# A change to a kernel

A Trainium2 kernel in Tile. Each change is traced through the code before it is run; then its result is given, and at the end why.

## The inputs

From the reference program:

~~~python
D_MODEL = 1024
BATCH = 1
SEQ = 1024
DEPTH = 1
NSA_HEADS = 8
NSA_KV_GROUPS = 2
NSA_HEAD_DIM = 64
CMP_BLOCK = 32
CMP_STRIDE = 16
CMP_HIDDEN = 128
SEL_BLOCK = 64
SEL_TOPK = 8
WINDOW = 512
Q_BLOCK = 128
GLA_HEADS = 4
GLA_DK = 64
GLA_DV = 128
GLA_CHUNK = 64
GLA_LOWRANK = 16
GLA_TAU = 16.0
D_FF = 2816
EPS = 1e-6
NEG_INF = -1e30
FORCE = 1e9
NSA_Q_W = NSA_HEADS * NSA_HEAD_DIM
NSA_KV_W = NSA_KV_GROUPS * NSA_HEAD_DIM
GLA_K_W = GLA_HEADS * GLA_DK
GLA_V_W = GLA_HEADS * GLA_DV
D_MIX = NSA_Q_W + GLA_V_W
IN_SPLITS = (NSA_Q_W, NSA_KV_W, NSA_KV_W, NSA_KV_W, NSA_KV_W, NSA_KV_W, NSA_KV_W, NSA_HEADS * 3, GLA_K_W, GLA_K_W, GLA_V_W, GLA_V_W, GLA_LOWRANK)
D_IN_PROJ = sum(IN_SPLITS)
kernel_name = 'nsa_gla_macaron_hybrid'
_drawn_inputs = setup_inputs
def setup_inputs(seed: int = 0) -> dict:
    key = jax.random.key(seed)
    ks = jax.random.split(key, 24)
    f32 = jnp.float32
    def nrm(k, shape, scale):
        return jax.random.normal(k, shape, f32) * scale
    def gain(k, n):
        return 1.0 + 0.02 * jax.random.normal(k, (DEPTH, n), f32)
    L = DEPTH
    return {
        'x': nrm(ks[0], (BATCH, SEQ, D_MODEL), 1.0),
        'ffn1_norm': gain(ks[1], D_MODEL),
        'ffn1_w_gate': nrm(ks[2], (L, D_MODEL, D_FF), D_MODEL ** -0.5),
        'ffn1_w_up': nrm(ks[3], (L, D_MODEL, D_FF), D_MODEL ** -0.5),
        'ffn1_w_down': nrm(ks[4], (L, D_FF, D_MODEL), D_FF ** -0.5),
        'mix_norm': gain(ks[5], D_MODEL),
        'w_in': nrm(ks[6], (L, D_MODEL, D_IN_PROJ), D_MODEL ** -0.5),
        'nsa_pe_k': nrm(ks[7], (L, CMP_BLOCK, NSA_HEAD_DIM), 0.02),
        'nsa_w1_k': nrm(ks[8], (L, CMP_BLOCK * NSA_HEAD_DIM, CMP_HIDDEN), (CMP_BLOCK * NSA_HEAD_DIM) ** -0.5),
        'nsa_w2_k': nrm(ks[9], (L, CMP_HIDDEN, NSA_HEAD_DIM), CMP_HIDDEN ** -0.5),
        'nsa_pe_v': nrm(ks[10], (L, CMP_BLOCK, NSA_HEAD_DIM), 0.02),
        'nsa_w1_v': nrm(ks[11], (L, CMP_BLOCK * NSA_HEAD_DIM, CMP_HIDDEN), (CMP_BLOCK * NSA_HEAD_DIM) ** -0.5),
        'nsa_w2_v': nrm(ks[12], (L, CMP_HIDDEN, NSA_HEAD_DIM), CMP_HIDDEN ** -0.5),
        'gla_w_a2': nrm(ks[13], (L, GLA_LOWRANK, GLA_K_W), GLA_LOWRANK ** -0.5),
        'gla_b_a': nrm(ks[14], (L, GLA_K_W), 0.1),
        'gla_norm': gain(ks[15], GLA_DV),
        'w_out': nrm(ks[16], (L, D_MIX, D_MODEL), D_MIX ** -0.5),
        'ffn2_norm': gain(ks[17], D_MODEL),
        'ffn2_w_gate': nrm(ks[18], (L, D_MODEL, D_FF), D_MODEL ** -0.5),
        'ffn2_w_up': nrm(ks[19], (L, D_MODEL, D_FF), D_MODEL ** -0.5),
        'ffn2_w_down': nrm(ks[20], (L, D_FF, D_MODEL), D_FF ** -0.5),
        'final_norm': 1.0 + 0.02 * jax.random.normal(ks[21], (D_MODEL,), f32),
    }
def setup_inputs(seed=0):
    import zlib
    import numpy as np
    out = dict(_drawn_inputs(seed))
    spreads = {}
    factors = {'ffn1_norm': 5.148,
     'mix_norm': 3.223,
     'nsa_pe_k': 200.0,
     'nsa_pe_v': 200.0,
     'gla_b_a': 3.404,
     'gla_norm': 21.069,
     'ffn2_norm': 29.276,
     'final_norm': 20.714}
    for name, (base, spread) in spreads.items():
        noise = np.random.default_rng([zlib.crc32(name.encode()), seed]).standard_normal(out[name].shape)
        drawn = base * np.exp(spread * noise) if base else spread * noise
        out[name] = __import__('jax').numpy.asarray(drawn.astype(out[name].dtype))
    for name, factor in factors.items():
        out[name] = (out[name] * factor).astype(out[name].dtype)
    return out
~~~

## The kernel

This version passes the check below. Parts that the changes do not touch are left out, as marked.

~~~python
from contextlib import ExitStack
import concourse.bass as bass
import concourse.tile as tile
from concourse import mybir
F32 = mybir.dt.float32
R32 = mybir.dt.float32r
BF = mybir.dt.bfloat16
I32 = mybir.dt.int32
AF = mybir.ActivationFunctionType
OP = mybir.AluOpType
AX = mybir.AxisListType
PSUM = bass.MemoryType.PSUM
D = 1024
T = 1024
KT = 8
FT = 22
EPS = 1e-6
NEG = -1e30
class Layer:
    def __init__(self, ctx, tc, ins, out, dbg):
        self.ctx, self.tc, self.nc = ctx, tc, tc.nc
        self.ins, self.out, self.dbg = ins, out, dbg
        nc = self.nc
        pool = lambda name, bufs=1, **kw: ctx.enter_context(tc.tile_pool(name=name, bufs=bufs, **kw))
        self.const = pool("const")
        self.ident = self.const.tile([128, 128], F32, name="ident")
        self.ones = self.const.tile([128, 1], F32, name="ones")
        self.gains = self.const.tile([128, 4, KT], F32, name="gains")
        self.mhalf = self.const.tile([128, 4], F32, name="mhalf")
        self.small = pool("small", 2)
        self.nt = pool("nt", 2)
        self.raw = pool("raw", 3)
        self.ps = pool("ps", 1, space=PSUM)
# ... lines 34 to 39 left out
        for _ in range(n):
# ... lines 41 to 51 left out
    def drain(self):
        while self.side:
            self.tick()
    def later(self, n):
        self.owed += n
    def weight(self, i):
        while self.wnext <= i:
            self.owed -= 1
            self.fetch()
        if any(w is self.wtile[i] for w, _ in self.wrest):
            self.settle()
        return self.wtile[i]
    def load_consts(self):
        nc = self.nc
        nc.vector.memset(self.ones, 1.0)
        nc.vector.memset(self.mhalf, -0.5)
        nc.gpsimd.dma_start(self.ident, self.ins["c_ident"])
        nc.gpsimd.dma_start(self.gains, self.ins["gains"])
        self.cg = self.const.tile([128, 256], F32, name="cg")
        nc.gpsimd.dma_start(self.cg, self.ins["c_gla"])
        self.gn = self.const.tile([128, 128], F32, name="gn")
        nc.gpsimd.dma_start(self.gn, self.ins["gla_norm"].to_broadcast([128, 128]))
    def open_inner(self, h=[]):
        self.inner = self.inner or ExitStack()
        pool = lambda name, bufs: self.inner.enter_context(self.tc.tile_pool(name=name, bufs=bufs))
        self.ring = [pool(f"w{i}", 2) for i in range(3)]
        hp = pool("hp", 1)
        return h + [hp.tile([128, 2, KT, 512], R32, name=f"h{i}") for i in range(len(h), 2)]
    def open_half(self):
        self.inner = ExitStack()
        hp = self.inner.enter_context(self.tc.tile_pool(name="h0p", bufs=1))
        return [hp.tile([128, 2, KT, 512], R32, name="h0")]
    def close_inner(self):
        self.inner.close()
        self.inner = None
    def pair(self):
        return self.ps.tile([128, 2, 512], F32, name="pair", tag="s", bufs=2)
    def one_bank(self, i):
        return self.ps.tile([128, 512], F32, name="bank", tag=f"b{i}")
    def bank(self):
        self.nbank += 1
        return self.one_bank(self.nbank % 3)
    def split(self, hi, lo, src):
        self.nc.scalar.activation(hi, src, AF.Copy)
        self.nc.vector.tensor_tensor(lo, src, hi.bitcast(F32), OP.subtract)
    def mm3(self, ps, w, x, first, last):
        mm = self.nc.tensor.matmul
        mm(ps, w[0], x[0], start=first, stop=False, skip_group_check=True)
        mm(ps, w[0], x[1], start=False, stop=False, skip_group_check=True)
        mm(ps, w[1], x[0], start=False, stop=last, skip_group_check=True)
    def weights(self, srcs):
        self.wsrc, self.wraw, self.wtile, self.wrest, self.wnext = list(srcs), {}, {}, [], 0
    def raws(self, i):
        for j in range(i, min(i + 3, len(self.wsrc))):
            if j not in self.wraw:
                self.wraw[j] = self.raw.tile([128, 1024], F32, name="raw", tag="raw")
                self.nc.sync.dma_start(self.wraw[j], self.wsrc[j])
    def fetch(self, n=1):
        for _ in range(n):
            i = self.wnext
            if i >= len(self.wsrc):
                return
            self.raws(i)
            w = self.ring[i % 6 // 2].tile([128, 2, 1024], R32, name="w", tag="w")
            self.settle()
            self.nc.scalar.activation(w[:, 0], self.wraw[i], AF.Copy)
            self.wrest.append((w, self.wraw[i]))
            self.wtile[i] = w
            self.wnext += 1
    def settle(self):
        for w, raw in self.wrest:
            self.nc.vector.tensor_tensor(w[:, 1], raw, w[:, 0].bitcast(F32), OP.subtract)
        self.wrest = []
    def squares(self, st, x, half, k, eng):
        nc = self.nc
        ts = slice(half * 512, half * 512 + 512)
        n = st["n"] = st.get("n", 0) + 1
        sq = self.nt.tile([128, 512], F32, name="acc", bufs=1) if n == 1 else self.nt.tile([128, 512], F32, name="sq")
        nc.scalar.activation(sq, x[:, k, ts], AF.Square)
        st.setdefault("sums", []).append(sq)
        if n > 2:
            acc, prev, _ = st["sums"]
            eng.tensor_tensor(acc, acc, prev, OP.add)
            del st["sums"][1]
    def rms(self, st):
        nc = self.nc
        ss = self.one_bank(3)[:, :4]
        for i, sq in enumerate(st["sums"]):
            for tt in range(4):
                nc.tensor.matmul(ss[:, tt:tt + 1], sq[:, tt * 128:tt * 128 + 128], self.ones,
                                 start=(i == 0 and tt == 0), stop=(i == 1 and tt == 3), skip_group_check=True)
        yield
        v = self.small.tile([128, 4], F32, name="v")
        nc.vector.tensor_scalar(v, ss, 1.0 / D, EPS, op0=OP.mult, op1=OP.add)
        r = self.small.tile([128, 4], F32, name="r")
# ... lines 147 to 150 left out
        for tt in range(4):
            nc.tensor.matmul(st["rb"][:, tt * 128:tt * 128 + 128], r[:, tt:tt + 1].to_broadcast([128, 128]),
                             self.ident, start=(tt == 0), stop=(tt == 3), skip_group_check=True)
        yield
    def norm(self, st, x, h, which, half):
# ... lines 156 to 161 left out
        for k in range(KT + 1):
            if rest:
                rest[0].tensor_tensor(*rest[1:], OP.subtract)
            if k < KT:
                hf = self.nt.tile([128, 512], F32, name="hf")
                nc.vector.scalar_tensor_tensor(hf, x[:, k, ts], self.gains[:, which, k:k + 1], st["rb"],
                                               op0=OP.mult, op1=OP.mult)
                nc.scalar.activation(h[half][:, 0, k], hf, AF.Copy)
                rest = (nc.vector if k % 2 else nc.gpsimd, h[half][:, 1, k], hf, h[half][:, 0, k].bitcast(F32))
            yield
    def ffn(self, x, h, w, post):
        nc, tc = self.nc, self.tc
        with ExitStack() as ctx:
            tmp = ctx.enter_context(tc.tile_pool(name="tmp", bufs=2))
            ap = ctx.enter_context(tc.tile_pool(name="ap", bufs=2))
            NC = FT // 2
            def gidx(c, j):
                return w + (4 * c if c < 2 else 6 * c - 2) + 2 * j
            def didx(c, j):
                return w + (6 * c + 8 if c < NC - 1 else 6 * NC - 2) + j
            def act(c, j, half, a):
                p = self.pair()
                t = tmp.tile([128, 512], F32, name="t")
# ... lines 185 to 195 left out
                self.split(a[:, 0], a[:, 1], t)
            def down(c, a, half, last=False, last_chunk=False):
                ts = slice(half * 512, half * 512 + 512)
                for ot in range(KT):
                    if not last_chunk:
                        p = self.one_bank(ot % 4)
                    else:
                        p = self.pair()[:, 0] if ot % 2 else self.bank()
                    os_ = slice(ot * 128, ot * 128 + 128)
                    for j in range(2):
# ... lines 206 to 214 left out
            for c in range(NC):
                a = {(j, half): ap.tile([128, 2, 512], R32, name=f"a{j}{half}")
                     for j in range(2) for half in range(2)}
                order = [(0, 0), (0, 1), (1, 0), (1, 1)] if c else [(0, 0), (1, 0), (0, 1), (1, 1)]
                for j, half in order:
                    if c == 0 and half:
                        self.drain()
                    act(c, j, half, a[j, half])
# ... lines 223 to 237 left out
    def fm(self, i, cols, h, half):
        p, w = self.bank(), self.weight(i)
        for k in range(KT):
            ks = slice(k * 128, k * 128 + cols)
            self.mm3(p[:cols], (w[:, 0, ks], w[:, 1, ks]), (h[half][:, 0, k], h[half][:, 1, k]),
                     k == 0, k == KT - 1)
            if k % 2:
                self.tick()
        return p
    def tm(self, p, ws, n, h, i, ks=range(KT), first=True, last=True):
        half, ts = i // 4, slice(i % 4 * 128, i % 4 * 128 + 128)
        per = 1024 // n
        mm = self.nc.tensor.matmul
        for k in ks:
            w = self.weight(ws + k // per)
            c = slice(k % per * n, k % per * n + n)
            a, b = h[half][:, 0, k, ts], h[half][:, 1, k, ts]
            f, l = first and k == 0, last and k == KT - 1
            mm(p, a, w[:, 0, c], start=f, stop=False, skip_group_check=True)
            mm(p, a, w[:, 1, c], start=False, stop=False, skip_group_check=True)
            mm(p, b, w[:, 0, c], start=False, stop=l, skip_group_check=True)
            if k % 2:
                self.tick()
    def gates_and_decays(self, gsT, gates, la, wa):
        nc = self.nc
        pg = self.pair()[:, 0].rearrange("p (i c) -> p i c", i=8)
        for i in range(8):
            nc.tensor.transpose(pg[:, i], gsT[:, i * 128:i * 128 + 128], self.ident[:64, :64])
        nc.scalar.activation(gates, pg[:, :, 32:64], AF.Tanh, scale=0.5)
        nc.vector.tensor_scalar(gates, gates, 0.5, 0.5, op0=OP.mult, op1=OP.add)
        yield
        zs = []
        for j in range(4):
# ... lines 271 to 273 left out
            for i in range(2):
                c = (2 * j + i) * 128
                nc.tensor.matmul(z[:, i], gsT[:32, c:c + 128], wa, start=(i == 0), stop=(i == 1),
                                 skip_group_check=True)
            nc.scalar.activation(la[:, 2 * j:2 * j + 2], z, AF.Abs)
            zs.append(z)
# ... lines 280 to 288 left out
    def gla(self, h, qk, la, gv, wr, og_dram, one, work):
        nc, tc, ins = self.nc, self.tc, self.ins
        triu, amask, gn = self.cg[:, :128], self.cg[:, 128:].bitcast(I32), self.gn
        S = [one.tile([128, 2, 256], F32, name=f"S{i}") for i in range(2)]
        A_sb = [one.tile([128, 4, 128], F32, name=f"A{i}") for i in range(2)]
        qz = [one.tile([128, 2, 2, 128], F32, name=f"qz{i}") for i in range(2)]
        for t in S[:1] + A_sb + qz:
            nc.vector.memset(t, 0.0)
        def decay(i):
            ts = slice(i * 128, i * 128 + 128)
            st = D[i] = {"p": self.pair()}
            b = st["p"][:, 0, :256].rearrange("p (a t) -> p a t", a=2)
            for pr in range(2):
                nc.tensor.matmul(b[:, pr], la[:, i, pr * 128:pr * 128 + 128], triu,
                                 start=(pr == 0), stop=(pr == 1), skip_group_check=True)
            return b
        def decay2(i, b):
            ts = slice(i * 128, i * 128 + 128)
            eb = work.tile([128, 2, 128], F32, name="eb", bufs=3)
            nc.scalar.activation(eb, b, AF.Exp)
            ki = work.tile([128, 2, 128], F32, name="ki")
            nc.scalar.activation(ki, b, AF.Exp, scale=-1.0)
            bl = work.tile([128, 4, 1], F32, name="bl")
            b4 = b.rearrange("p a (c t) -> p (a c) t", c=2)
            nc.vector.tensor_copy(bl, b4[:, :, 63:64])
            es = work.tile([128, 4, 64], F32, name="es")
# ... lines 315 to 320 left out
        def decay3(i):
            ts = slice(i * 128, i * 128 + 128)
            for j in range(2):
                s = slice(j * 64, j * 64 + 64)
                nc.gpsimd.tensor_tensor(qz[i % 2][s, :, j], qk[s, 0:2, ts], D[i]["eb"][s], OP.mult)
        def scores(i, p):
            A = p[:, 1].rearrange("p (h t) -> p h t", h=4)
            for pr in range(2):
                nc.tensor.matmul(A[:, 2 * pr:2 * pr + 2], D[i]["ki"][:, pr], qz[i % 2][:, pr],
                                 start=True, stop=True)
            kp = p[:, 0, 256:].rearrange("p (a t) -> p a t", a=2)
            for pr in range(2):
                nc.tensor.transpose(kp[:, pr], D[i]["kst"][:, pr], self.ident)
            return A, kp
        def scores2(i, A, kp):
            am = A_sb[i % 2]
            nc.vector.copy_predicated(am, amask[:, None, :].to_broadcast([128, 4, 128]), A)
            kt = work.tile([128, 2, 128], F32, name="kt")
            nc.scalar.activation(kt, kp, AF.Copy)
            D[i].update(am=am, kt=kt)
        def update(kt, v):
            kv = self.pair().rearrange("p c (a v) -> p c a v", a=2)
            for c in range(2):
                cs = slice(c * 64, c * 64 + 64)
                for pr in range(2):
                    nc.tensor.matmul(kv[:, c, pr], kt[cs, pr], v[cs, pr * 256:pr * 256 + 256],
                                     start=True, stop=True)
            return kv
        def inter(i, c, o, eb, kv):
            cs = slice(c * 64, c * 64 + 64)
            if i or c:
                for hd in range(4):
                    nc.tensor.matmul(o[cs, hd], qz[i % 2][:, hd // 2, hd % 2, cs],
                                     S[c][:, hd // 2, hd % 2 * 128:hd % 2 * 128 + 128],
                                     start=False, stop=(c == 1 and hd == 3), skip_group_check=True)
            if i < 7 or c == 0:
                for pr in range(2):
                    nc.vector.scalar_tensor_tensor(S[1 - c][:, pr], S[c][:, pr],
                                                   eb[:, pr, c * 64 + 63:c * 64 + 64], kv[:, c, pr],
                                                   op0=OP.mult, op1=OP.add)
        def finish(i, o, sg):
            og = self.nt.tile([128, 512], F32, name="acc", bufs=1).rearrange("p (h t) -> p h t", h=4)
            nc.scalar.activation(og, o, AF.Square)
            ss = work.tile([128, 4], F32, name="ss")
            nc.vector.tensor_reduce(ss, og, AX.X, OP.add)
            nc.vector.tensor_scalar(ss, ss, 4.0 / 128, 4.0 * EPS, op0=OP.mult, op1=OP.add)
            nc.gpsimd.tensor_tensor(ss, ss, self.mhalf, OP.pow)
            og = self.nt.tile([128, 512], F32, name="sq").rearrange("p (h t) -> p h t", h=4)
            for hd in range(4):
                nc.vector.scalar_tensor_tensor(og[:, hd], o[:, hd], ss[:, hd:hd + 1], sg[:, hd],
                                               op0=OP.mult, op1=OP.mult)
            return og
        def out(i, og):
            pT = self.one_bank(3)
            for hd in range(4):
                nc.tensor.transpose(pT[:, hd * 128:hd * 128 + 128], og[:, hd], self.ident)
            ot = work.tile([128, 2, 512], R32, name="ot", bufs=1)
            self.split(ot[:, 0], ot[:, 1], pT)
            half, ts = i // 4, slice(i % 4 * 128, i % 4 * 128 + 128)
            for s in range(2):
                nc.sync.dma_start(og_dram[half][:, s, 4:8, ts],
                                  ot[:, s].bitcast(F32).rearrange("p (h t) -> p h t", h=4))
        def lead():
            for i in range(2):
                b = decay(i)
                decay2(i, b)
                yield
                decay3(i)
                yield
                yield
            p = self.pair()
            sc = scores(0, p)
            scores2(0, *sc)
            yield
# ... lines 395 to 397 left out
        for i in range(8):
# ... lines 399 to 406 left out
            if i < 7:
                sc = scores(i + 1, p)
            if b is not None:
                decay2(i + 2, b)
            if sc:
# ... lines 412 to 415 left out
            for hd in range(4):
                nc.tensor.matmul(o[:, hd], am[:, hd], gv[:, i, hd * 128:hd * 128 + 128],
                                 start=(hd == 0), stop=False, skip_group_check=True)
            inter(i, 0, o, eb, kv)
            self.tm(pr, wr, 512, h, i, range(4, 8))
            sg = work.tile([128, 4, 128], F32, name="sg", bufs=1)
# ... lines 422 to 427 left out
            nc.gpsimd.tensor_tensor(sg, sg, gn[:, None, :].to_broadcast([128, 4, 128]), OP.mult)
            if og is not None:
                out(i - 1, og)
            og = finish(i, o, sg)
# ... lines 432 to 434 left out
    def compress(self, X, K1c, K2c, Vc, one):
        nc, tc, ins = self.nc, self.tc, self.ins
        kx = one.tile([128, 64], F32, name="kx")
# ... lines 438 to 442 left out
        W = []
        for b in range(2):
            W.append([one.tile([128, 16, 128], F32, name="w1"), one.tile([128, 64], F32, name="w2"),
                      one.tile([128, 16], F32, name="pe")])
# ... lines 447 to 449 left out
        for b, (w1, w2, pe) in enumerate(W):
# ... lines 451 to 453 left out
            for j in range(16):
                nc.tensor.matmul(pz, w1[:, j], X[b][:, :, j:j + 8 * 62 + 1:8], start=(j == 0), stop=False,
                                 skip_group_check=True)
                nc.tensor.matmul(p[:, 128:129], w1[:, j], pe[:, j:j + 1], start=False, stop=(j == 15),
                                 skip_group_check=True)
                if j % 8 == 7:
                    yield
            pb = one.tile([128, 1], F32, name="pb")
            nc.vector.tensor_copy(pb, p[:, 128:129])
            z = one.tile([128, 126], F32, name="z")
            nc.vector.tensor_scalar(z, p[:, :126], pb, None, op0=OP.add)
            u = one.tile([128, 126], F32, name="u")
# ... lines 466 to 471 left out
            c = one.tile([64, 128], F32, name="c")
            p2 = pair[:, 1]
            yield
            if b == 0:
                nc.tensor.matmul(p2[:64, :126], w2, u, start=True, stop=True)
                nc.scalar.activation(c[:, :126], p2[:64, :126], AF.Copy, scale=0.5)
                cv = c[:, :126].rearrange("p (g n) -> p g n", g=2)
# ... lines 479 to 481 left out
            else:
                for g in range(2):
                    nc.tensor.matmul(p2[:63, g * 64:g * 64 + 64], u[:, g * 63:g * 63 + 63], w2,
                                     start=True, stop=True)
                nc.scalar.activation(c[:63], p2[:63, :128], AF.Copy, scale=0.5)
                for g in range(2):
                    s = slice(g * 64, g * 64 + 63)
                    cg = c[:63, g * 64:g * 64 + 64]
                    hi = one.tile([64, 64], R32, name="hi")
# ... lines 491 to 493 left out
    def queries(self, w, q0, h, Q1d, Q2d, K2, masks, st):
        nc, tc, ins = self.nc, self.tc, self.ins
        cm, idb, cs = masks
        kx = st.tile([128, 1024], F32, name="kx")
        nc.sync.dma_start(kx[64:], ins["c_kx"])
        nc.sync.dma_start(cs, ins["c_sel"])
        def fill():
            for b in range(2):
                for g in range(2):
                    if b == 0:
                        nc.gpsimd.tensor_copy(K2[b, g][64:], kx[64:])
                    else:
                        nc.gpsimd.tensor_copy(K2[b, g][64:96], kx[64:96])
                        nc.gpsimd.memset(K2[b, g][96:].bitcast(F32), 0.0)
            ca = st.tile([128, 1024], F32, name="kx")[:, :768]
            nc.sync.dma_start(ca, ins["c_mask"])
            nc.gpsimd.tensor_copy(cm, ca)
            nc.gpsimd.tensor_copy(idb, self.ident)
        for r in range(4):
            for half in range(2):
                p = self.fm(w + r, 128, h, half) if r else q0[half]
                q = st.tile([128, 2, 512], R32, name="q", bufs=2)
                qf = st.tile([128, 512], F32, name="qf", bufs=2)
# ... lines 517 to 526 left out
    def keys(self, w, h, K1, K2, V, side):
# ... lines 528 to 540 left out
        for j in range(4):
# ... lines 542 to 544 left out
            for i in range(2):
                nc.scalar.activation(V[:, 2 * j + i, :, :64], p[:, i], AF.Copy)
                nc.vector.tensor_tensor(V[:, 2 * j + i, :, 64:], p[:, i],
                                        V[:, 2 * j + i, :, :64].bitcast(F32), OP.subtract)
    def compressed(self, b, Q1, Q2, res, masks, small, wide, out, select=None):
        nc = self.nc
        cm, idb, cs = masks
        mc = cm[:, 256 + b * 64:256 + b * 64 + 64]
        many = lambda t: t[:, :, None].to_broadcast([128, 8, 64])
        s = self.one_bank(3).rearrange("p (h n) -> p h n", h=8)
        nc.tensor.matmul(s, idb, mc[:, None, :].to_broadcast([128, 8, 64]), start=True, stop=False,
                         skip_group_check=True)
        for r in range(4):
            for g in range(2):
                i = 2 * r + g
                nc.tensor.matmul(s[:, i], Q1[:, r, g], self.K1c[:, g], start=False, stop=False,
                                 skip_group_check=True)
                nc.tensor.matmul(s[:, i], Q2[:, r, g], self.K2c[:, g], start=False, stop=(i == 7),
                                 skip_group_check=True)
            yield
        yield
        nm = small("nm")
        nc.vector.tensor_reduce(nm, s, AX.X, OP.max)
        yield
        p = wide("pc")
        nc.vector.tensor_tensor(p, s, many(nm), OP.subtract)
        yield
        yield
        nc.scalar.activation(p, p, AF.Exp)
        yield
        yield
        den = small("den")
        nc.vector.tensor_reduce(den, p, AX.X, OP.add)
        yield
        nc.vector.reciprocal(den, den)
        if b == 0:
            nc.vector.tensor_scalar(den, den, cs[:, 384:385], None, op0=OP.mult)
        gc = small("gc")
        nc.vector.tensor_copy(gc.rearrange("p (r g) -> p r g", g=2),
                              self.gates[:, b, :24].rearrange("p (g r c) -> p r g c", g=2, r=4)[:, :, :, 0])
        if select:
            nc.gpsimd.tensor_tensor(p, p, many(den), OP.mult)
            pg = wide("pg")
            nc.gpsimd.tensor_tensor(pg, p, many(gc), OP.mult)
            yield
            yield from select(b, p, Q2)
        else:
            nc.vector.tensor_tensor(gc, gc, den, OP.mult)
            pg = p
            nc.gpsimd.tensor_tensor(pg, p, many(gc), OP.mult)
# ... lines 595 to 597 left out
        for r in range(4):
            nc.tensor.transpose(pT[:, r * 128:r * 128 + 128],
                                pg[:, 2 * r:2 * r + 2].rearrange("p g n -> p (g n)"), self.ident)
        yield
# ... lines 602 to 606 left out
    def attention(self, queries, Q, res, K1, K2, V, og_dram, h0, masks):
        nc, tc, ins, gates, Vc = self.nc, self.tc, self.ins, self.gates, self.Vc
        with ExitStack() as ctx:
            pp = ctx.enter_context(tc.tile_pool(name="pp", bufs=6))
            tp = ctx.enter_context(tc.tile_pool(name="tp", bufs=5))
            one = ctx.enter_context(tc.tile_pool(name="one", bufs=1))
            sp = ctx.enter_context(tc.tile_pool(name="sp", bufs=2))
            cm, idb, cs = masks
            md, mw = cm[:, :128], cm[:, 128:256]
            keep = cs[:, 0:64].rearrange("p (b s) -> p b s", b=4)
            add = cs[:, 64:128].rearrange("p (b s) -> p b s", b=4)
            tri = cs[:, 128:384].rearrange("p (j i) -> p j i", i=16)
            selT = one.tile([128, 2, 128], F32, name="selT")
            nc.vector.memset(selT, 0.0)
            cnt = [0, 0]
            def tbank():
                cnt[0] += 1
                return self.one_bank(cnt[0] % 2)
            def select(b, p, Q2):
                yield
                ip = sp.tile([128, 2, 16, 4], F32, name="ip", bufs=1)
                pr = p.rearrange("p (r g) n -> p g n r", g=2)
                nc.vector.tensor_reduce(ip.rearrange("p g s f -> p g (s f)"), pr, AX.X, OP.add)
                yield
                im = sp.tile([128, 2, 16], F32, name="im")
                nc.vector.tensor_reduce(im, ip, AX.X, OP.add)
                nc.vector.tensor_tensor(im[:, :, 1:], im[:, :, 1:], ip[:, :, :15, 3], OP.add)
                nc.vector.tensor_tensor(im, im, keep[:, b - 4, None, :].to_broadcast([128, 2, 16]), OP.mult)
# ... lines 635 to 637 left out
                rk = sp.tile([128, 2, 16], F32, name="rk")
                for g in range(2):
                    vi = im[:, g, None, :].to_broadcast([128, 16, 16])
                    vj = im[:, g, :, None].to_broadcast([128, 16, 16])
                    c1 = sp.tile([128, 16, 16], F32, name="c1", bufs=1)
                    c2 = sp.tile([128, 16, 16], F32, name="c2", bufs=1)
                    nc.vector.tensor_tensor(c1, vi, vj, OP.is_equal)
                    yield
                    nc.vector.tensor_tensor(c2, vi, vj, OP.is_gt)
                    nc.gpsimd.tensor_tensor(c1, c1, tri, OP.mult)
                    nc.gpsimd.tensor_tensor(c1, c1, c2, OP.add)
                    yield
                    yield
                    nc.vector.tensor_reduce(rk[:, g], c1, AX.X, OP.add)
                    yield
                nc.vector.tensor_scalar(sel, rk, 7.5, NEG, op0=OP.is_ge, op1=OP.mult)
                for _ in range(4):
                    yield
                sT = self.one_bank(3)
                for g in range(2):
                    nc.tensor.transpose(sT[:, g * 128:g * 128 + 128], selT[:, g], self.ident)
                yield
                for g in range(2):
                    nc.vector.tensor_copy(Q2[96:, :, g],
                                          sT[96:, None, g * 128:g * 128 + 128].to_broadcast([32, 4, 128]))
                    yield
            def soft(b, br, rs, g, Q1, Q2):
                lo = max(0, b - 4) if br else 0
                n = (b + 1 - lo) * 128
                nr = len(rs)
                nch = 2 if n > 512 else 1
                w = n // nch
                s = self.pair()
                for i, r in enumerate(rs):
                    for c in range(nch):
                        k0 = lo * 128 + c * w
                        for q, kk in ((Q1, K1), (Q2, K2)):
                            nc.tensor.matmul(s[:, i + c, :w], q[:, r, g], kk[br, g][:, k0:k0 + w], start=(q is Q1),
                                             stop=False, skip_group_check=True)
                    masks = [(n - 128, md)]
                    if br and b >= 4:
                        masks.append((0, mw))
                    for m0, m in masks:
                        c = i + m0 // w
                        o0 = m0 % w
                        nc.tensor.matmul(s[:, c, o0:o0 + 128], idb, m, start=False, stop=True, skip_group_check=True)
                sv = s[:, :nr * nch, :w]
                if nr * n > 640 or (nr == 1 and not br):
                    p = pp.tile([128, 1024], F32, name="p", tag="p0")
                else:
                    p = pp.tile([128, 640], F32, name="p", tag="p1")
                p = p[:, :nr * n].rearrange("p (r n) -> p r n", r=nr)
                den = sp.tile([128, 2], F32, name="den1", bufs=4)
                nm = sp.tile([128, 2], F32, name="nm1", bufs=4)
                def top():
                    if nr == 1:
                        nc.vector.tensor_reduce(nm[:, :1], sv, AX.XY, OP.max, negate=True)
                    else:
                        nc.vector.tensor_reduce(nm, sv, AX.X, OP.max, negate=True)
                def exp():
                    for i in range(nr):
                        nc.scalar.activation(p[:, i].rearrange("p (c w) -> p c w", c=nch), sv[:, i * nch:i * nch + nch],
                                             AF.Exp, bias=nm[:, i:i + 1], accum_out=den[:, i:i + 1])
                def scale():
                    rd = sp.tile([128, 2], F32, name="rd", bufs=4)
                    nc.vector.reciprocal(rd[:, :nr], den[:, :nr])
                    for i, r in enumerate(rs):
                        hd = g * 4 + r
                        gt = gates[:, b, hd * 3 + 1 + br:hd * 3 + 2 + br]
                        nc.gpsimd.tensor_scalar(p[:, i], p[:, i], rd[:, i:i + 1], gt, op0=OP.mult, op1=OP.mult)
                return dict(p=[p[:, i] for i in range(nr)], lo=lo, nk=n // 128, top=top, exp=exp, scale=scale)
            mm = nc.tensor.matmul
            late, slot = [], [0]
            def flush(keep=0):
                while len(late) > keep:
                    if keep and late[0][0] and ends and ends[-1][1] == slot[0]:
                        return
                    late.pop(0)[1]()
            def tiles(b, br, g, P, st):
                lo, nk = P[0]["lo"], P[0]["nk"]
                heads = [p for u in P for p in u["p"]]
                def step(k):
                    cnt[0] += 1
                    t = self.one_bank(cnt[0] % 2)
                    for r in range(4):
                        nc.tensor.transpose(t[:, r * 128:r * 128 + 128], heads[r][:, k * 128:k * 128 + 128],
                                            self.ident)
                    yield
                    pt = tp.tile([128, 2, 512], R32, name="pt", tag="pt")
                    nc.scalar.activation(pt[:, 0], t, AF.Copy)
                    yield
                    nc.vector.tensor_tensor(pt[:, 1], t, pt[:, 0].bitcast(F32), OP.subtract)
                    def product():
                        if br and k == 0:
                            st["o", g] = self.one_bank(2)
                            for i in range(2):
                                mm(st["o", g], Vc[:, g], st["pc"][:, i], start=(i == 0), stop=False,
                                   skip_group_check=True)
                        o, v = st["o", g], V[:, lo + k, 2 * br + g]
                        last = not br and k == nk - 1
                        mm(o, v, pt[:, 0], start=False, stop=False, skip_group_check=True)
                        mm(o, v, pt[:, 1], start=False, stop=last, skip_group_check=True)
                        if last:
                            ends.append((collect(b, g, o), slot[0]))
                            next(ends[-1][0])
                    late.append((br and k == 0, product))
                    yield
                return [step(k) for k in range(nk)]
            def collect(b, g, o):
                f = self.nt.tile([128, 512], F32, name="sq")
                nc.scalar.activation(f, o, AF.Copy)
                yield
                lo = self.nt.tile([128, 512], F32, name="hf")[:64]
                nc.scalar.activation(lo, f[64:], AF.Copy)
                yield
                nc.gpsimd.tensor_tensor(lo, f[:64], lo, OP.add)
                yield
                hi = self.nt.tile([128, 512], F32, name="hf")[:64]
                nc.scalar.activation(hi.bitcast(R32), lo, AF.Copy)
                yield
                nc.gpsimd.tensor_tensor(lo.bitcast(R32), lo, hi, OP.subtract)
                half, ts = b // 4, slice(b % 4 * 128, b % 4 * 128 + 128)
                eng = nc.gpsimd if (b, g) == (7, 1) else nc.sync
                for s, t in enumerate((hi, lo)):
                    eng.dma_start(og_dram[half][g * 64:g * 64 + 64, s, 0:4, ts],
                                  t.rearrange("p (r t) -> p r t", r=4))
            ends = []
            units = [(b, g, br, rs) for b in range(8) for g in range(2) for br in (1, 0)
                     for rs in (((0, 1), (2, 3)) if b < 4 else ((0,), (1,), (2,), (3,)))]
            def step_ends():
                for e in list(ends):
                    if next(e[0], ends) is ends:
                        ends.remove(e)
            def scores(n):
                if n >= len(units):
                    return None
                b, g, br, rs = units[n]
                if rs[0] == 0 and br and g == 0 and b:
                    self.drain()
                    if b < 7:
                        Q[b + 1] = queries(b + 1)
                return soft(b, br, rs, g, *Q[b])
            work, done, prev, P = [], [], None, {}
            nxt = scores(0)
            for n, (b, g, br, rs) in enumerate(units):
                cur, slot[0] = nxt, n
                for d in done:
                    d[0] += 1
                if done and done[0][0] > (3 if b > 4 else 2):
                    work += done.pop(0)[1]
                    quota, owed = len(work) * len(rs) / 4, 0.5
                take = []
                if work:
                    owed += quota
                    take = [work.pop(0) for _ in range(min(int(owed), len(work)))]
                    owed -= len(take)
                def side():
                    if b < 7:
                        self.tick(len(rs))
                cur["top"]()
                if prev:
                    prev["scale"]()
                for t in 2 * take[:2]:
                    next(t)
                cur["exp"]()
                side()
                for t in take[:2]:
                    next(t)
                nxt = scores(n + 1)
                side()
                flush(2)
                for t in take[2:]:
                    for _ in range(3):
                        next(t)
                flush(2)
                side()
                prev = cur
                step_ends()
                P.setdefault((b, g, br), []).append(cur)
                if rs[-1] == 3:
                    done.append([0, tiles(b, br, g, P[b, g, br], res[b])])
                if 0 < b < 7 and br and 2 in rs and g == 0:
                    self.side.append(self.compressed(
                        b + 1, *Q[b + 1], res[b + 1], masks, lambda n: sp.tile([128, 8], F32, name=n),
                        lambda n: sp.tile([128, 8, 64], F32, name=n, bufs=1),
                        lambda: tp.tile([128, 2, 512], R32, name="pct", tag="pct", bufs=2),
                        select if b >= 3 else None))
                if (b, g, br, rs[0]) == (7, 0, 1, 0):
                    self.weights(self.wproj)
                    self.raws(0)
                if (b, g, br, rs[0]) == (5, 0, 1, 0):
                    for s in range(2):
                        for k in range(0, KT, 4):
# ... lines 831 to 839 left out
            flush()
        return step_ends, ends
    def mixer(self, x, h, w, free_x, new_x):
        nc, tc, ins = self.nc, self.tc, self.ins
        xs = self.xs
        Q1d = self.dram.tile([8, 128, 4, 2, 128], F32, name="Q1d")
        Q2d = self.dram.tile([8, 64, 4, 2, 128], F32, name="Q2d")
        og = [self.dram.tile([128, 2, KT, 512], F32, name=f"og{i}") for i in range(2)]
        gates, K1c, K2c, Vc = self.gates, self.K1c, self.K2c, self.Vc
        with ExitStack() as c2:
            gp = c2.enter_context(tc.tile_pool(name="gp", bufs=1))
            la = gp.tile([128, 8, 256], F32, name="la")
            qk = gp.tile([128, 4, T], F32, name="qk")
            with ExitStack() as c1:
                one = c1.enter_context(tc.tile_pool(name="one", bufs=1))
                gsT = one.tile([64, T], F32, name="gsT")
                unit = one.tile([64, 1], F32, name="unit")
                nc.gpsimd.dma_start(unit, ins["c_unit"])
                X = [one.tile([128, 2, 512], F32, name=f"X{b}") for b in range(2)]
                def ev(i, half, p):
# ... lines 860 to 862 left out
                    elif i > 2:
                        nc.scalar.activation(qk[:, i - 3, ts], p, AF.Copy, scale=0.125 if i < 5 else 1.0)
                    else:
                        p2 = p.rearrange("p (t e) -> p t e", e=2)
                        for g in range(2):
                            for e in range(2):
                                f = nc.vector.tensor_copy if e else nc.scalar.copy
                                f(X[i - 1][e * 64:e * 64 + 64, g, half * 256:half * 256 + 256],
                                  p2[g * 64:g * 64 + 64, :, e])
                for half in range(2):
                    if half:
                        self.drain()
                    for i in range(3 if half else 5):
                        ev(i, half, self.fm(w + i, 64 if i == 0 else 128, h, half))
                        if half:
                            self.later(1)
                free_x()
                cp = c1.enter_context(tc.tile_pool(name="cp", bufs=2))
                wa = cp.tile([32, 256], F32, name="wa", bufs=1)
                nc.gpsimd.dma_start(wa, ins["w_a2"])
                comp = self.compress(X, K1c, K2c, Vc, cp)
                next(comp)
                self.side += [self.gates_and_decays(gsT, gates, la, wa), comp]
                for i, half in ((3, 1), (4, 1), (5, 0), (5, 1), (6, 0), (6, 1)):
# ... lines 887 to 890 left out
            gq = c2.enter_context(tc.tile_pool(name="gq", bufs=1))
            work = c2.enter_context(tc.tile_pool(name="work", bufs=2))
            gv = gq.tile([128, 8, 512], F32, name="gv")
            gla = self.gla(h, qk, la, gv, w + 11, og, gq, work)
            next(gla)
            for i in range(8):
                p = self.one_bank(i % 2)
# ... lines 898 to 900 left out
            self.drain()
            next(gla)
            q0 = []
            for half in range(2):
# ... lines 905 to 908 left out
        with ExitStack() as c3:
            kp = c3.enter_context(tc.tile_pool(name="kp", bufs=1, side="right"))
            K1 = {(b, g): kp.tile([128, T], R32, name=f"K1{b}{g}") for b in range(2) for g in range(2)}
            K2 = {(b, g): kp.tile([128, T], R32, name=f"K2{b}{g}") for b in range(2) for g in range(2)}
            vp = c3.enter_context(tc.tile_pool(name="vp", bufs=1, side="right"))
            V = vp.tile([128, 8, 4, 128], R32, name="V")
            cm = vp.tile([128, 768], BF, name="cm")
            idb = vp.tile([128, 128], BF, name="idb")
            cs = vp.tile([128, 4 * 32 + 256 + 1], F32, name="cs")
            masks = cm, idb, cs
            with tc.tile_pool(name="st", bufs=1, side="right") as st:
                self.queries(w + 15, q0, h, Q1d, Q2d, K2, masks, st)
            qp = c3.enter_context(tc.tile_pool(name="qp", bufs=2, side="right"))
            def queries(b):
                Q1 = qp.tile([128, 4, 2, 128], R32, name="Q1")
                Q2 = qp.tile([128, 4, 2, 128], R32, name="Q2")
                nc.gpsimd.dma_start(Q1, Q1d[b])
                nc.gpsimd.dma_start(Q2[:64], Q2d[b])
                nc.gpsimd.dma_start(Q2[64:], ins["c_qx"][b])
                return Q1, Q2
            Q = {b: queries(b) for b in range(2)}
            res = {b: {} for b in range(8)}
            side = [self.compressed(
                b, *Q[b], res[b], masks, lambda n: self.small.tile([128, 8], F32, name=n),
                lambda n: self.nt.tile([128, 512], F32, name="hf").rearrange("p (h n) -> p h n", h=8),
                lambda: self.raw.tile([128, 1024], F32, name="raw", tag="raw").bitcast(R32)
# ... lines 935 to 938 left out
            h = self.open_half()
            step_ends, ends = self.attention(queries, Q, res, K1, K2, V, og, h[0], masks)
        h = self.open_inner(h)
        x = new_x()
# ... lines 943 to 946 left out
        self.fetch(2)
        while ends:
            step_ends()
            self.fetch(1)
# ... lines 951 to 954 left out
        load(1)
        self.dump("o0", h[0].bitcast(F32))
        self.dump("o1", h[1].bitcast(F32))
        return x, h
    def dump(self, name, t):
        if name in self.dbg:
            self.nc.sync.dma_start(self.dbg[name], t)
    def run(self, ffn=True):
        nc, tc, ins = self.nc, self.tc, self.ins
        st = [None]
        def new_x():
            st[0] = ExitStack()
            p = st[0].enter_context(tc.tile_pool(name="xp", bufs=1, side="right"))
            return p.tile([128, KT, T], F32, name="x")
        def free_x():
            st[0].close()
        def order(w):
            r = [w[f, m] for f in range(4) for m in range(2)]
            for c in range(FT // 2 - 1):
                r += [w[2 * c + j, 2] for j in range(2)]
                if c + 2 < FT // 2:
                    r += [w[2 * c + 4 + j, m] for j in range(2) for m in range(2)]
            return r + [w[FT - 2, 2], w[FT - 1, 2]]
        self.gates = self.const.tile([128, 8, 32], F32, name="gates")
        self.K1c = self.const.tile([128, 2, 64], R32, name="K1c")
        self.K2c = self.const.tile([128, 2, 64], R32, name="K2c")
        self.Vc = self.const.tile([128, 2, 128], R32, name="Vc")
        w1 = order(ins["w_f1"])
        n1, nin = len(w1), ins["w_in"].shape[0]
        self.wproj = [ins["w_out"][i % KT] for i in range(KT + 2)] + order(ins["w_f2"])
        x = new_x()
# ... lines 986 to 995 left out
        def first(half):
            for k in range(KT):
                self.squares(ns[half], x, half, k, nc.vector)
                yield
            self.fetch(2)
            yield from self.norm(ns[half], x, h, 0, half)
# ... lines 1002 to 1006 left out
        self.xs = self.dram.tile([128, KT, T], F32, name="xs")
        def post(half, ot):
            self.squares(ns2[half], x, half, ot, nc.gpsimd if half else nc.vector)
            if ot % 4 == 3:
                ts, ks = slice(half * 512, half * 512 + 512), slice(ot - 3, ot + 1)
                nc.sync.dma_start(self.xs[:, ks, ts], x[:, ks, ts])
            if ot == KT - 1:
                self.drain()
                self.side.append(self.norm(ns2[half], x, h, 1, half))
# ... lines 1016 to 1031 left out
        def finish(half):
            ts = slice(half * 512, half * 512 + 512)
            yield from self.rms(ns4[half])
            for k in range(KT):
                nc.vector.scalar_tensor_tensor(x[:, k, ts], x[:, k, ts], self.gains[:, 3, k:k + 1],
                                               ns4[half]["rb"], op0=OP.mult, op1=OP.mult)
                nc.sync.dma_start(self.out[:, k, ts], x[:, k, ts])
                if k % 2:
                    yield
        def post2(half, ot):
            self.squares(ns4[half], x, half, ot, nc.vector)
            if ot == KT - 1:
                self.side.append(finish(half))
# ... lines 1045 to 1048 left out
def build(tc, ins, out, dbg=None, **kw):
    with ExitStack() as ctx:
        Layer(ctx, tc, ins, out, dbg or {}).run(**kw)
def pack(inputs):
# ... lines 1053 to 1064 left out
    at = dict(q=0, kc=512, vc=640, ks=768, vs=896, kw=1024, vw=1152, gn=1280, gq=1304, gk=1560, gv=1816,
              gr=2328, ga=2840)
    col = lambda n, o=0, m=128: w[:, at[n] + o:at[n] + o + m]
    zero = lambda m: np.zeros((D, m), np.float32)
    feat = lambda c: c.reshape(8, 128, 128).transpose(1, 0, 2).reshape(128, 1024)
    rows = lambda c: list(c.reshape(c.shape[1] // 128, 1024 // c.shape[1], 128, c.shape[1])
                          .transpose(0, 2, 1, 3).reshape(-1, 128, 1024))
    tiles = [feat(np.concatenate([col("ga", 0, 16), zero(16), col("gn", 0, 24), zero(72)], 1))]
# ... lines 1073 to 1099 left out
    same = (i[:, None] <= i[None]) & (i[:, None] // 64 == i[None] // 64)
# ... lines 1101 to 1133 left out
def kernel(**inputs):
    import numpy as np
    import concourse.bacc as bacc
    from concourse.bass_utils import run_bass_kernel_spmd
    nc = bacc.Bacc("TRN2", target_bir_lowering=False, num_devices=1)
    arrays, ins = {}, {}
    for name, a in pack(inputs).items():
        arrays[f"in_{name}_dram"] = a
        ins[name] = nc.dram_tensor(f"in_{name}_dram", a.shape, mybir.dt.from_np(a.dtype),
                                   kind="ExternalInput").ap()
    out = nc.dram_tensor("out_0_dram", (128, KT, T), F32, kind="ExternalOutput").ap()
# ... lines 1145 to 1150 left out
~~~

## The check

Each version is built for the chip and then run in the instruction-level simulator with its race detector on. The run must end, and the outputs must be finite and agree with the reference within bounds. A version can fail by a data race, a semaphore race, a deadlock, NaN or inf, wrong values, a read of memory that it has not written, or a refusal by the build. The simulator fills memory that was never written with NaN and refuses most reads of bytes that still belong to an earlier tile. Tile gives a tile its slot at its first write; tiles of one tag take their slots in the order in which the code first writes them, while other ready work may be reordered; a deadlock over slots is found when the kernel is built. The race detector takes semaphore waits and drains, with what follows from them, as order. Queue order serves between TensorE's matmuls and transposes, except in the row-tile case below; on another engine it does not order a compute instruction's write after an earlier compute instruction's read, whatever the distance. It also counts as data races, when nothing orders them, two engines on one PSUM bank and 32-partition quadrant, reads included; two matmuls from different row tiles of one tiling mode into one bank and quadrant; and two Pool instructions in which different Q7 cores both read or both write the same 16 partitions, the cores being counted from each operand's start partition. A wait on an engine's compute instruction covers its earlier compute instructions. Most reads of SBUF or PSUM bytes last written under another tensor's name are refused, padding included.

## Change 1, to the kernel above

~~~diff
--- before.py
+++ after.py
@@ -668,38 +668,42 @@
                 nch = 2 if n > 512 else 1
                 w = n // nch
                 s = self.pair()
+                if nr == 4:
+                    s = s.rearrange("p c (i w) -> p (c i) w", i=2)
+                per = 2 if nr == 4 else 1
                 for i, r in enumerate(rs):
                     for c in range(nch):
                         k0 = lo * 128 + c * w
                         for q, kk in ((Q1, K1), (Q2, K2)):
-                            nc.tensor.matmul(s[:, i + c, :w], q[:, r, g], kk[br, g][:, k0:k0 + w], start=(q is Q1),
-                                             stop=False, skip_group_check=True)
+                            nc.tensor.matmul(s[:, i + c, :w], q[:, r, g], kk[br, g][:, k0:k0 + w],
+                                             start=(q is Q1 and i % per == 0), stop=False, skip_group_check=True)
                     masks = [(n - 128, md)]
                     if br and b >= 4:
                         masks.append((0, mw))
                     for m0, m in masks:
                         c = i + m0 // w
                         o0 = m0 % w
-                        nc.tensor.matmul(s[:, c, o0:o0 + 128], idb, m, start=False, stop=True, skip_group_check=True)
+                        nc.tensor.matmul(s[:, c, o0:o0 + 128], idb, m, start=False, stop=(i % per == per - 1),
+                                         skip_group_check=True)
                 sv = s[:, :nr * nch, :w]
                 if nr * n > 640 or (nr == 1 and not br):
                     p = pp.tile([128, 1024], F32, name="p", tag="p0")
                 else:
                     p = pp.tile([128, 640], F32, name="p", tag="p1")
                 p = p[:, :nr * n].rearrange("p (r n) -> p r n", r=nr)
-                den = sp.tile([128, 2], F32, name="den1", bufs=4)
-                nm = sp.tile([128, 2], F32, name="nm1", bufs=4)
+                den = sp.tile([128, 4], F32, name="den1", bufs=4)
+                nm = sp.tile([128, 4], F32, name="nm1", bufs=4)
                 def top():
                     if nr == 1:
                         nc.vector.tensor_reduce(nm[:, :1], sv, AX.XY, OP.max, negate=True)
                     else:
-                        nc.vector.tensor_reduce(nm, sv, AX.X, OP.max, negate=True)
+                        nc.vector.tensor_reduce(nm[:, :nr], sv, AX.X, OP.max, negate=True)
                 def exp():
                     for i in range(nr):
                         nc.scalar.activation(p[:, i].rearrange("p (c w) -> p c w", c=nch), sv[:, i * nch:i * nch + nch],
                                              AF.Exp, bias=nm[:, i:i + 1], accum_out=den[:, i:i + 1])
                 def scale():
-                    rd = sp.tile([128, 2], F32, name="rd", bufs=4)
+                    rd = sp.tile([128, 4], F32, name="rd", bufs=4)
                     nc.vector.reciprocal(rd[:, :nr], den[:, :nr])
                     for i, r in enumerate(rs):
                         hd = g * 4 + r
@@ -763,7 +767,7 @@
                                   t.rearrange("p (r t) -> p r t", r=4))
             ends = []
             units = [(b, g, br, rs) for b in range(8) for g in range(2) for br in (1, 0)
-                     for rs in (((0, 1), (2, 3)) if b < 4 else ((0,), (1,), (2,), (3,)))]
+                     for rs in (((0, 1, 2, 3),) if b < 2 else ((0, 1), (2, 3)) if b < 4 else ((0,), (1,), (2,), (3,)))]
             def step_ends():
                 for e in list(ends):
                     if next(e[0], ends) is ends:
~~~

### Trace

1. The diff, hunk by hunk.
 - `soft`, top: for `nr == 4` the `pair()` tile (tag "s", two banks) is viewed as four 256-column rows. `per` is 2 there, else 1.
 - Score matmuls: `start` is set only for Q1 with `i % per == 0`. The mask's `stop` is set only at `i % per == per - 1`.
 - `den1`, `nm1`, `rd` in pool `sp` grow from 2 to 4 columns. `top` writes `nm[:, :nr]`.
 - `units`: b = 0 and b = 1 get one unit of four heads per (b, g, br) instead of two units of two heads. This changes the iteration count, `len(rs)`, `quota`, `slot[0]`, and the pace of `done`, `late` and `ends`. These pace bank b2 and the `nt` tags "sq" and "hf".

2. View and indices. `s.rearrange("p c (i w) -> p (c i) w", i=2)` on [128, 2, 512] has strides 512 and 256, so (c i) merges into [128, 4, 256]. For b = 0, n = 128; for b = 1, n = 256 in both branches, since lo = 0. nch = 1, so `s[:, i, :w]` fits in a row of 256. The mask has m0 = n - 128: b = 0 gives c = i, o0 = 0; b = 1 gives m0 // 256 = 0, o0 = 128. In bounds.

3. Does dropping `start` for odd heads add onto stale data? Head 0's Q1 has `start=True` and clears the written bits of the whole 2 KiB bank over all four quadrants. Head 1's Q1 then finds its columns 256.. clear and overwrites. Its Q2 and mask add. The Trainium skill's PSUM page gives this as a working idiom: first flag only on the first matmul of the bank, groups on disjoint columns. Heads 2 and 3 repeat it in the second bank. For nr = 2 or 1, `per` = 1 gives the old flags. Closed by the clear on heads 0 and 2.

4. Softmax tiles. `sv` is [128, 4, w]; `nm[:, :4]` matches it. `p` for b = 0 is 512 columns (tag p1, 640), for b = 1 it is 1024 (tag p0, 1024). `exp` writes all four `den` columns that `reciprocal(rd[:, :nr], den[:, :nr])` reads. For nr = 2 only two columns are written and read. The growth is bytes per tile. No unwritten read.

5. Unit conditions. `rs[0] == 0 and br and g == 0 and b` holds for unit 4 (b = 1), so `Q[2]` exists before `2 in rs` appends the compression for b = 2 at the end of iteration 4. The drain in `scores(8)`, called in iteration 7, finishes it before b = 2. `rs[-1] == 3` holds for each four-head unit. `heads` collects four entries from one unit. Closed.

6. Is the pace of the tiles still right? Units 0..7 are now G0..G7: G0 = (0,g0,br1), G1 = (0,g0,br0), G2 = (0,g1,br1), G3 = (0,g1,br0), G4 = (1,g0,br1) and so on. nk is 1 for b = 0 and 2 for b = 1. A group appended at iteration n with count 0 reaches 3 > 2 at n + 3. `quota = len(work) * 4 / 4`, owed starts at 0.5, so the whole group is taken in one iteration. Each generator gets its three `next` calls before the first or second `flush(2)`.

7. Running `late` by hand.
 - Iteration 3: G0 product; late has 1.
 - Iteration 4: G1; late has 2.
 - Iteration 5: G2; late has 3. `flush(2)` pops G0, which takes bank 2 for (0, g0).
 - Iteration 6: G3; pops G1. It is last (`not br and k == nk - 1`), so end A = collect(0, 0) is appended with slot 6, and `next` emits its `f` copy.
 - Iteration 7: G4 has two steps; quota 2, owed 2.5, take 2. Late is G2, G3, G4k0, G4k1. `flush(2)` must pop two.
 The guard `late[0][0] and ends and ends[-1][1] == slot[0]` sees 6 against 7, so G2 pops, and then G3 pops. G3 is last, so end B = collect(0, 1) is appended with slot 7.
 So the two ends are one iteration apart.

8. Was that spacing present before? In the former units, G0..G3 end at iterations 1, 3, 5, 7 and are popped from `done` at 4, 6, 8, 10. G1's product runs at iteration 10. G4's two steps are taken at 12 and 13 (quota 1), so G2 runs at 12 and G3 at 13. The ends were three iterations apart, which lets A go through lo (10), add (11), hi (12) before B's lo (13).

9. Does one iteration of spacing fit the "hf" slots? `self.nt = pool("nt", 2)`, and both `lo = self.nt.tile([128, 512], F32, name="hf")[:64]` and `hi = ...name="hf"` use that tag with no other `bufs`, so there are two slots. `step_ends` advances each end once per iteration, in list order:
 - iteration 6: A writes lo_A (hf slot 0);
 - iteration 7: A adds into lo_A; B writes lo_B (hf slot 1);
 - iteration 8: A writes hi_A, the third hf tile; B adds into lo_B;
 - iteration 9: A subtracts hi_A from lo_A and sends both by DMA; B writes hi_B.

10. Can hi_A get a slot? First writes within a tag follow code order: lo_A, lo_B, hi_A, hi_B. lo_A is free only after `nc.gpsimd.tensor_tensor(lo.bitcast(R32), lo, hi, OP.subtract)` and the DMA of `lo`; that subtraction reads hi_A. lo_B is free only after B's subtraction, which reads hi_B, and hi_B comes after hi_A in the tag. So hi_A waits for lo_A, which waits for hi_A; the other slot also waits behind hi_A. Reordering ready work does not help, because lo_B's first write precedes hi_A's. The cycle follows from the trace order alone.

11. Could an omitted line alter the spacing? `flush`, `tiles`, `collect`, `step_ends` and the loop through iteration 9 are printed in full. The lines left out of `compressed`, `tick`, `queries` and `__init__` do not change `late`, `ends` or `done`, which are local to `attention`. The pool size 2 of `nt` is printed. Other users of "hf" could only take more slots.

12. Remaining places. Bank 2: G2's `one_bank(2)` at iteration 7 follows A's `f` copy, emitted at iteration 6, so its release does not need later first writes. Tag "sq": f_A and f_B fit its two slots. At the transition to b = 2, quota halves with `len(rs)` = 2 and leftovers drain by iteration 11. These close.

13. Weighing. The PSUM flags, shapes and softmax tiles hold. The one fault found is the slot cycle on tag "hf" between collect(0, 0) and collect(0, 1), certain for every schedule since allocation order is fixed. It would be found when the kernel is built, ahead of any simulated value. The forecast is a deadlock.

Verdict before the run: it deadlocks (chance of passing: 4 in 100).

### Result

The version deadlocked.

~~~text
DeadlockException: Deadlock detected!
Tile hf_7416 (needed by I-7417, InstActivation from kernel.py::760) is waiting for a slot of tag 'hf' (without tag= or offset=, a tile's tag is its name) of pool 'nt' (bufs=2); all of that tag's slots are held by hf_7328, hf_7382.
Tile bank_7466 (needed by I-7467, InstMatmult from kernel.py::727) is waiting for a slot of tag 'b0' of pool 'ps' (bufs=1); all of that tag's slots are held by bank_7424.
If the tiles on a line above must be live at the same time, raise bufs= for their tag or give some of them another tag.
  line 1149, in kernel: with tile.TileContext(nc) as tc:
~~~

## Trying a fix

Step 10 found this cycle: hf_7416, needed by I-7417 at line 760, is hi_A, and hf_7328 and hf_7382 are lo_A and lo_B in the two slots. The repair stores `hi` in `f[:64]`, already consumed by the addition, so each end takes one "hf" slot.

~~~diff
--- before.py
+++ after.py
@@ -757,5 +757,5 @@
                 nc.gpsimd.tensor_tensor(lo, f[:64], lo, OP.add)
                 yield
-                hi = self.nt.tile([128, 512], F32, name="hf")[:64]
+                hi = f[:64]
                 nc.scalar.activation(hi.bitcast(R32), lo, AF.Copy)
                 yield
~~~

Each end now holds one "hf" and one "sq" tile, so two overlapping ends fit. `f` lives longer: the third end's copy in iteration 9 must wait for A's subtraction and DMAs, but these need no later tile or ScalarE work. The copy over `f[:64]` waits for the GpSimd addition that reads it. Pool space does not grow. A second fault hidden behind the deadlock, in left-out lines or PSUM flags, remains the main risk. Chance of passing: 85 in 100.

The patched version passed the check.

The pass confirms that one "hf" tile per collect suffices; the patched version was not run on a chip. The patch cures the fault and keeps the four-head units. It gives up early release of the "sq" slot, now held until the subtraction and the DMA of `hi` are done. The forecast's "the third end's copy in iteration 9" is false: `flush(2)` emits it in iteration 10.

## Why change 1 failed

A tile that is freed only by an instruction reading a later tile of its own tag needs a slot left for that later tile. Here the subtraction in `collect` reads both `lo` and `hi`, and first writes of a tag keep code order, as the check states. Before the change the spacing protected these lines: collects began at iterations 10 and 13, so the first wrote `hi` before the second wrote `lo`.

On a chip. The build stops while the instructions are being ordered, so no program exists and nothing reaches a chip.

The trace in hindsight. The verdict before the run was right, and by the right cause. Steps 7 to 10 decided it, and their iterations 6 to 9 and the earlier ends at 10 and 13 agree with the code.

Step 6 is false as a general statement: "the whole group is taken in one iteration" holds for G0 to G4. G5 is popped from `done` at iteration 8, where `len(rs)` is 2, so its two steps go at 8 and 9. Both "hf" slots are already held by then, but the same count moves the third collect to iteration 10.

Step 11 set left-out lines aside and did not name lines 831 to 839, which begin inside the loop; the message's holders agree with its spacing. The patched version keeps the flags and shapes of steps 2 to 4, and its pass settles those doubts for the simulator.

To carry over. When a change alters how many units feed a deferred pipeline, recount how far apart its multi-step generators start, and list the first writes of each shared tag across those in flight against `bufs`. If each holds one tile until it gets a second of the same tag, two such generators over two slots deadlock when the second takes its first tile before the first has taken its second.
